# A change to a kernel

A Trainium2 kernel in raw Bass. Each change is traced through the code before it is run; then its result is given, and at the end why.

## The inputs

From the reference program:

~~~python
D_MODEL = 1024
BATCH = 1
SEQ = 512
DEPTH = 2
HEAD_DIM = 64
N_Q_HEADS = 8
N_KV_HEADS = 2
ATTN_WIDTH = N_Q_HEADS * HEAD_DIM
KV_WIDTH = N_KV_HEADS * HEAD_DIM
LRU_HEADS = 4
LRU_WIDTH = LRU_HEADS * HEAD_DIM
CONV_GROUPS = 4
CONV_WIDTH = CONV_GROUPS * HEAD_DIM
MIX_WIDTH = ATTN_WIDTH + LRU_WIDTH + CONV_WIDTH
IN_SPLITS = (ATTN_WIDTH, KV_WIDTH, KV_WIDTH, LRU_WIDTH, LRU_WIDTH, CONV_WIDTH, CONV_WIDTH, CONV_WIDTH)
IN_PROJ_WIDTH = sum(IN_SPLITS)
WINDOW = 128
BLOCK = 128
LRU_CONV_K = 4
SHORT_CONV_K = 3
LRU_C = 8.0
D_FF = ((8 * D_MODEL // 3 + 127) // 128) * 128
N_SUBLAYERS = 3
N_MOD = 3 * N_SUBLAYERS
EPS = 1e-6
NEG_INF = -1e30
GRID_W = 64
CTX_LEN = 256
N_MIXERS = 4
QBLOCK = 128
ROPE_BASE = 10000.0
LN_EPS = 1e-5
RMS_EPS = 1e-6
NEG_INF_2 = -1e30
DEEPNORM_ALPHA = (2.0 * DEPTH) ** 0.25
DEEPNORM_BETA = (8.0 * DEPTH) ** -0.25
MLA_HEADS = 16
MLA_NOPE_DIM = 64
MLA_ROPE_DIM = 32
MLA_V_DIM = 64
MLA_Q_LORA = 384
MLA_KV_LORA = 256
NA_HEADS = 16
NA_ROWS = 8
def setup_inputs(seed=0):
    out = dict(first_inputs(seed))
    for name, value in second_inputs(seed + 1).items():
        if name != "x":
            out[name + "_2"] = value
    return out
def setup_inputs(seed=0):
    import zlib
    import numpy as np
    out = dict(_drawn_inputs(seed))
    spreads = {}
    factors = {'attn_sinks': 2.971,
     'lru_gate_a_b': 8.0,
     'lru_gate_x_b': 8.0,
     'g_final': 2.831,
     'ctx_2': 5.454,
     'ada_b_2': 8.0,
     'ffn_conv_b_2': 37.583,
     'mla_q_norm_2': 8.0,
     'mla_kv_norm_2': 8.0,
     'mla_w_qb_2': 4.497,
     'na_rpb_2': 64.0}
    for name, (base, spread) in spreads.items():
        noise = np.random.default_rng([zlib.crc32(name.encode()), seed]).standard_normal(out[name].shape)
        drawn = base * np.exp(spread * noise) if base else spread * noise
        out[name] = jnp.asarray(drawn.astype(out[name].dtype))
    for name, factor in factors.items():
        out[name] = (out[name] * factor).astype(out[name].dtype)
    return out
~~~

## The kernel

This version passes the check below. Parts that the changes do not touch are left out, as marked.

~~~python
import numpy as np
import concourse.bass as bass
from concourse import mybir
F32 = mybir.dt.float32
F32R = mybir.dt.float32r
ACT = mybir.ActivationFunctionType
ALU = mybir.AluOpType
AX_X = mybir.AxisListType.X
ds = bass.ds
P = 128
D = 1024
S = 512
C = 256
KD = D // P
DEPTH = 2
FF = 2816
FC = FF // P
# ... lines 18 to 23 left out
G_ALL = G_ADA + DEPTH * ADA_PANELS
CTX_COL = 2 * G_ALL
MOD_COLS = CTX_COL + 2 * DEPTH * ADA_PANELS
# ... lines 27 to 31 left out
T = C + S
NH = 16
PER = 4
LQ, LKV, NOPE, ROPE = 384, 256, 64, 32
DQ = NOPE + ROPE
GRID, NA_ROWS, NA_COLS, QC, KC_ = 64, 8, 16, 16, 32
ROWS = S // GRID
# ... lines 39 to 42 left out
        self.at = {}
# ... lines 44 to 48 left out
class Chain:
    def __init__(self, eng, sem):
        self.eng, self.sem, self.n = eng, sem, 0
    def step(self, ins):
        ins.then_inc(self.sem, 1)
        self.n = self.n + 1
        return self.n
    def wait(self, value):
        self.eng.wait_ge(self.sem, value)
    def link(self, ins):
        self.wait(self.step(ins))
    def loop(self, count, per, body, unroll=0):
        for i in range(unroll):
            body(i, i == count - 1)
        if unroll == count:
            return
        start = self.n - unroll * per
        if count > unroll + 1:
            with self.eng.Fori(unroll, count - 1) as i:
                self.n = start + i * per
                body(i, False)
        self.n = start + (count - 1) * per
        body(count - 1, True)
        assert self.n == start + count * per, (self.n - start - (count - 1) * per, per)
# ... lines 73 to 100 left out
def gu_step(w, half, norm_first, gemv, conv=None, N=S, ctx=False):
    k0, n = HALVES[half]
    wp = weight_panels(w)
    return dict(kind="gu", iters=n // 2, shapes=[(KD, 2 * P)] * 2, n=n, wait_h=norm_first, gemv=gemv, conv=conv, k0=k0, N=N, ctx=ctx,
                dma=lambda i, j: [(None, wp[:, :, ds((j if conv is None else 1 - j) * FF + k0 * P + (i * 2 if j else i) * (P if j else 2 * P), 2 * P)])],
                totals=dict(g_read=n // 2, product=n // 2, hid_hi=n // 2, hid_lo=n // 2,
                            g_affine=n // 2 if conv is not None else 0, g_conv=n // 2 if conv is not None else 0,
                            u_affine=n // 2 if conv is not None else 0))
SUMS = {None: {}, "ln": {}, "square": dict(squared=KD, square_summed=1), "mean": dict(mean_summed=1)}
HT = S // 2
def tail_of(step):
# ... lines 112 to 123 stand in the diff
def mods_of(l):
    m, cm = (lambda k: 2 * G_ADA + l * 2 * ADA_PANELS + k * KD), (lambda k: CTX_COL + l * 2 * ADA_PANELS + k * KD)
    return mods_step(G_ADA + (l + 1) * ADA_PANELS, [(m(0), m(6), m(0)), (cm(0), cm(6), m(0))], None,
                     plus=[(m(1), None), (m(4), None), (cm(1), None), (cm(4), None)])
def plan_block2(a, col, last_dn):
    steps = []
    for l in range(DEPTH):
        m = lambda k: 2 * G_ADA + l * 2 * ADA_PANELS + k * KD
        cm = lambda k: CTX_COL + l * 2 * ADA_PANELS + k * KD
        wo = weight_panels((a["mla_w_o_2"] if l == 0 else a["na_w_o_2"])[0])
        w_gu, w_dn = a["ffn_w_in_2"][l], a["ffn_w_out_2"][l]
# ... lines 135 to 162 left out
def mla_in_step(a):
# ... lines 164 to 169 left out
    return dict(kind="mla_in", iters=1, shapes=[(KD, hi - lo) for lo, hi in spans] + [(KD, P)],
                dma=dma,
                totals=dict(low_out=4, low_sq=5, low_sum=2, low_dev=2, low_full=5, low_hi=5, low_lo=5,
                            pe_rot=1, pe_key=1, rope_in=48))
def mla_step(a):
# ... lines 175 to 184 left out
    return dict(kind="mla", iters=n, shapes=[(3, PER * DQ), (2, PER * P)], dma=dma,
                totals=dict(fill_made=11 * n, fill_out=11 * n, q_rot=n,
# ... lines 187 to 192 left out
def na_step(a):
    w = weight_panels(a["na_w_qkv_2"][0])
    def dma(i, j):
        kind, n = NA_PANELS[j]
# ... lines 197 to 200 left out
    return dict(kind="na", iters=1, shapes=[(KD, 2 * P)] * len(NA_PANELS), dma=dma,
                totals=dict(fill_made=na_made(32), fill_out=33, bias_in0=PER // 2 * n * 16 * ROWS, bias_in1=PER // 2 * n * 16 * ROWS,
# ... lines 203 to 220 left out
    kind, n = part[0], part[1]
# ... lines 222 to 226 left out
def norm_step(mode, A, B=None, N=S, ctx=False, dst="h", then=None, fused=False):
    tot = {}
    if mode != "mod_h":
        tot.update(deviation=1)
    if mode == "ln_x":
        tot.update(centred=KD)
    if mode != "mod_h" and not (fused and mode != "ln_x"):
        tot.update(SUMS["square"])
    if mode == "ln_x" and not fused:
        tot.update(SUMS["mean"])
    if mode in ("rms_x", "ln_x"):
        tot.update(x_new=KD)
    if mode in ("rms_h", "mod_h") or then:
        tot.update(h_full=KD, h_hi=KD, h_ready=KD)
    return dict(kind="norm", mode=mode, A=A, B=B, N=N, ctx=ctx, dst=dst, then=then, fused=fused, totals=tot)
# ... lines 242 to 245 left out
        tot.update(half_used=1, half_added=1, squared=2 * n, square_summed=2)
    if g is not None:
        tot.update(x_new=KD)
    return dict(kind="rms", then=then, tail=tail, mods=mods, g=g, totals=tot)
def ln_step(tail, A, B, then):
    tot = dict(half_used=1, half_added=1, mean_summed=2, centred=2 * KD, squared=2 * KD, square_summed=2, deviation=2, r_made=2, r_spread=2,
               h_full=2 * KD, h_hi=2 * KD, h_ready=2 * KD, r_kept=2, x_scaled=KD, x_kept=KD)
    if tail["ctx_gate"] is not None:
        tot.update(ctx_used=1)
    return dict(kind="ln", tail=tail, A=A, B=B, then=then, totals=tot)
def end_step(tail, A, B):
    return dict(kind="end", tail=tail, A=A, B=B,
                totals=dict(half_used=1, half_added=1, mean_summed=2, centred=2 * KD, squared=2 * KD, square_summed=2, deviation=2, r_made=2, r_spread=2,
                            x_scaled=2 * KD, x_new=2 * KD, o_tr=4, o_out=4))
def mods_step(need, lo, hi, plus=(), half=()):
    return dict(kind="mods", need=need, spans=[(lo, hi, lo)] if isinstance(lo, int) else lo, plus=plus, half=half, totals={})
def plan_block1(a, col):
    steps = [dict(kind="load", totals=dict(row_tile=7, row_col=7, x_tr=KD, x_in=KD, c_act=1, squared=KD, square_summed=2)),
             dict(kind="prologue", gemvs=range(PROLOGUE), totals={})]
    M = 2 * MOD_PANELS
    for l in range(DEPTH):
        m = lambda k: l * M + k * KD
        gn = lambda s: col["g_norm"] + (l * 3 + s) * KD
        w_gu, w_dn = (a["w_ffn1_gu"][l], a["w_ffn2_gu"][l]), (a["w_ffn1_down"][l], a["w_ffn2_down"][l])
        free = [(8, 14, 18, 23), (55, 61, 65, 70)][l]
        before = steps[-1] if l else None
# ... lines 272 to 281 stand in the diff
                  mixer_step(a, l, [range(27, 32), range(74, 78)][l]),
                  proj_step(mixer_out_dma(a["w_out"][l]), m(5), [range(32, 36), range(78, 81)][l], sums="square", order=MIX_ORDER)]
        steps += [rms_step((m(7), m(6)), steps[-1], mods_step(l * MOD_PANELS + 36, m(6), m(9), plus=[(m(7), gn(2))], half=[m(8)]))]
        free = [(36, 42, 46, 51), (81, 87, 91, None)][l]
        steps += [gu_step(w_gu[1], 0, True, free[0]),
                  dn_step(w_dn[1], 0, m(8), free[1]),
# ... lines 288 to 295 stand in the diff
MIX_SUMS = (2, 4, 6, 7)
MIX_GEMVS = (0, 2, 3, 5)
GATE_BANKS = ((4, 5), (3, 7))
MIX_ORDER = (4, 5, 0, 1, 2, 6, 7, 3)
def mixer_step(a, l, gemvs):
# ... lines 301 to 312 left out
    return dict(kind="mixer", iters=1, shapes=[(KD, 2 * P)] * 8, dma=dma, l=l, gemvs=list(gemvs), w=a["w_in"][l],
                totals=dict(in_evac=13, mix_fill=5, lconv=2, gates_mm=2, gates_r=2, gates_i=2, lru_t=1, lru_m=1, lru_q=1, lru_a=1, lru_s=1, v_turned=1, v_in=1,
# ... lines 315 to 325 left out
def build(nc, a, out):
    rows = vector_rows(a)
    col, at = {}, 0
# ... lines 329 to 334 left out
    PLAN = plan_block1(a, col)
    PLAN = PLAN + plan_block2(a, col, PLAN[-1])
    n_panels, n_gemvs, raw_count = 0, 0, [0, 0]
    for st in PLAN:
# ... lines 339 to 353 left out
    streams = [st for st in PLAN if st["shapes"]]
    for st, following in zip(streams, streams[1:] + [None]):
        st["following"] = following
    for before, st in zip(PLAN, PLAN[1:]):
        st["pre"] = before if before["kind"] in ("rms", "ln") else None
    totals = Counts()
    for st in PLAN:
# ... lines 361 to 365 left out
    def sb(name, shape, dt=F32, at=None):
        size = 4 * int(np.prod(shape[1:]))
        off = place[0] if at is None else at
        if at is None:
            place[0] += -(-size // 32) * 32
        assert base + off + size <= nc.sbuf_usable_end, (name, base + off + size, nc.sbuf_usable_end)
        return nc.alloc_sbuf_tensor_at(name, shape, dt, offset=base + off)
    x = sb("x", [P, KD * S])
    hc_at = place[0]
    hc = sb("hc", [P, KD * C])
    h_at = place[0]
    h_hi = sb("h_hi", [P, KD * S], F32R)
# ... lines 378 to 394 left out
    modc = sb("modc", [P, MOD_COLS])
    colv = sb("colv", [P, row_tiles * P])
    c_col = sb("c_col", [P, 3 * KD])
    ident = sb("ident", [P, P])
    mean_m = sb("mean_m", [P, P])
    ones = sb("ones", [P, 1])
# ... lines 401 to 406 stand in the diff
    x_out = sb("x_out", [P, 4, D], at=hid)
    mq = sb("mq", [P, 4, S], at=hid)
    mk = sb("mk", [P, S], at=hid + 8192)
# ... lines 410 to 417 left out
    att_t = sb("att_t", [P, 2, 8, P], at=spare)
# ... lines 419 to 436 left out
    c0_hi = sb("c0_hi", [P, KD * C], F32R, at=g_raw_at)
    c0_lo = sb("c0_lo", [P, KD * C], F32R, at=g_raw_at + 8192)
# ... lines 439 to 465 left out
    nk = sb("nk", [P, 2, T], at=g_raw_at + 4096)
# ... lines 467 to 478 left out
    ps_all = nc.alloc_psum_tensor("ps_all", [P, 8, S], F32)
    ps_g, ps_u, ps_d = ps_all[:, 0:2, :], ps_all[:, 2:4, :], ps_all[:, 4:6, :]
# ... lines 481 to 490 left out
    sem = {n: nc.alloc_semaphore(n) for n in names}
# ... lines 492 to 515 left out
    def w_view(t, slot, shape):
        nk, n = shape
# ... lines 518 to 531 left out
    def part_view(t, st, j, part):
        nk = st["shapes"][j][0] // 2
# ... lines 534 to 541 left out
    def _(sp):
        def load_panel(st, i, j):
# ... lines 544 to 546 left out
            for where, ap in parts:
                dst = w_view(raw, j % 2, st["shapes"][j])
                if where and where[0] == "cols":
                    dst = dst[:, :, where[1]:where[1] + where[2]]
                elif where and where[0] == "k":
                    dst = dst[where[3]:where[4], where[1]:where[2], :]
# ... lines 553 to 581 left out
        for st in PLAN:
# ... lines 583 to 596 left out
                sp.wait_ge(sem["down1"], b["down1"])
# ... lines 598 to 616 left out
                sp.wait_ge(sem["h_ready"], b["h_ready"])
# ... lines 618 to 620 left out
            elif st["kind"] == "na":
                def biases(i, pair):
                    if i:
                        sp.wait_ge(sem["bias_made"], b["bias_made"] + i * 16 - 8 * (1 - pair))
                    for g in range(2):
                        h = PER * i + 2 * pair + g
                        for row in range(ROWS):
                            dst = bias_w[pair][row * QC:(row + 1) * QC, g, :, :].rearrange("q m n -> q (m n)")
# ... lines 629 to 637 left out
                sp.wait_ge(sem["h_ready"], b["h_ready"])
# ... lines 639 to 655 left out
            elif st["shapes"] and st["kind"] in ("gu", "dn", "proj", "mla"):
                def one(i, g, loaded=False):
# ... lines 658 to 665 left out
                            sp.wait_ge(sem["h_ready"], b["h_ready"])
# ... lines 667 to 698 left out
    def _(pool):
# ... lines 700 to 705 left out
        def split_lo(target):
# ... lines 707 to 716 left out
            nk = st["shapes"][j][0]
# ... lines 718 to 723 left out
        def h_low(b, n, k, N, full, to):
            hi, lo = to
            pool.wait_ge(sem["h_hi"], b["h_hi"] + n + 1)
            nc.gpsimd.tensor_tensor(lo[:, k * N:(k + 1) * N], full, hi[:, k * N:(k + 1) * N].bitcast(F32),
                                    ALU.subtract).then_inc(sem["h_ready"], 1)
        split_lo((streams[0], 0, 0))
        split_lo((streams[0], 0, 1))
        for st in PLAN:
# ... lines 732 to 737 left out
            elif st["kind"] == "mixer":
                for j in range(7):
                    split_lo(ahead(st, 0, j, True))
                for n, k in enumerate(MIX_ORDER):
                    pool.wait_ge(sem["h_hi"], b["h_hi"] + n + 1)
                    hi, lo = mix_rows(k)
                    nc.gpsimd.tensor_tensor(lo, mixed(k), hi.bitcast(F32), ALU.subtract).then_inc(sem["h_ready"], 1)
# ... lines 745 to 759 left out
            elif st["kind"] == "na":
# ... lines 761 to 777 left out
                for u in range(NA_ALL):
# ... lines 779 to 783 left out
                    if u >= 25:
                        h_low(b, u - 25, u - 25, S, on_lat[:, u - 25, :], (h_hi, h_lo))
                h_low(b, KD - 1, KD - 1, S, on_lat[:, KD - 1, :], (h_hi, h_lo))
# ... lines 787 to 798 stand in the diff
            name = tail_name(tail)
            if h == 0:
                act.wait_ge(sem["half_added"], b["half_added"] + 1)
# ... lines 802 to 808 left out
        def high(n):
            h, k = n // KD, n % KD
            act.wait_ge(sem["h_full"], b["h_full"] + n + 1)
            c0 = st["then"][1] + k
            nc.scalar.activation(h_hi[:, half(k, h)], scaled[:, n % 2, :], ACT.Identity, bias=modc[:, c0:c0 + 1]).then_inc(sem["h_hi"], 1)
# ... lines 814 to 829 left out
    def ln_act(st, b, act, split_hi):
        tail = st["tail"]
        square_of = squares.rearrange("p k n -> p (k n)")
        def square(n):
# ... lines 834 to 839 left out
        def high(n):
            h, k = n // KD, n % KD
            act.wait_ge(sem["h_full"], b["h_full"] + n + 1)
            nc.scalar.activation(h_hi[:, half(k, h)], scaled[:, n % 2, :], ACT.Identity, bias=lbs_col[:, k:k + 1]).then_inc(sem["h_hi"], 1)
# ... lines 844 to 861 left out
    def end_act(st, b, act):
        square_of = squares.rearrange("p k n -> p (k n)")
        c_b = st["B"]
        def square(n):
# ... lines 866 to 875 left out
        def rows_out(t):
            act.wait_ge(sem["o_tr"], b["o_tr"] + t + 1)
            nc.scalar.activation(x_out[:, t, :].rearrange("p (c n) -> p c n", c=2), ps_all[:, row_banks[t]:row_banks[t] + 2, :], ACT.Copy).then_inc(sem["o_out"], 1)
# ... lines 879 to 893 left out
    def mixer_act(st, b, act, split_hi):
# ... lines 895 to 915 left out
        def gate(m, to, bias, done):
# ... lines 917 to 944 left out
            nc.scalar.activation(mix_rows(k)[0], mixed(k), ACT.Copy).then_inc(sem["h_hi"], 1)
# ... lines 946 to 1114 left out
    def na_act(st, b, act, split_hi):
# ... lines 1116 to 1150 left out
        def copy(u):
# ... lines 1152 to 1154 left out
            nc.scalar.activation(half_nt(u, 0), ps_all[:, 4, :].rearrange("p (u q) -> p u q", q=HD), ACT.Copy).then_inc(sem["copied0"], 1)
# ... lines 1156 to 1159 left out
        def high(k):
            act.wait_ge(sem["s_kept"], b["s_kept"] + k + 1)
            nc.scalar.activation(h_hi[:, k * S:(k + 1) * S], on_lat[:, k, :], ACT.Copy).then_inc(sem["h_hi"], 1)
# ... lines 1163 to 1184 left out
    def _(act):
        ch = Chain(act, sem["act_chain"])
# ... lines 1187 to 1230 left out
        def norm_high(st, k):
            b, N = st["base"], st["N"]
            act.wait_ge(sem["h_full"], b["h_full"] + k + 1)
            nc.scalar.activation(dst_of(st)[0][:, k * N:(k + 1) * N], full_t[:, k % 2, 0:N], ACT.Copy).then_inc(sem["h_hi"], 1)
        for st in PLAN:
# ... lines 1236 to 1238 left out
            if st["kind"] == "load":
# ... lines 1240 to 1247 left out
                    nc.scalar.activation(x[:, k * S:(k + 1) * S], ps_g[:, k % 2, :], ACT.Copy).then_inc(sem["x_in"], 1)
                act.wait_ge(sem["x_in"], KD)
                for k in range(KD):
# ... lines 1251 to 1260 stand in the diff
                    if "squared" in st["totals"]:
                        for n in ("x_in", "down0", "down1", "proj0", "proj1", "x_new"):
                            if b[n] and st["mode"] != "ln_x":
                                act.wait_ge(sem[n], b[n])
                        if b["h_ready"]:
                            act.wait_ge(sem["h_ready"], b["h_ready"])
# ... lines 1267 to 1276 left out
                if "h_hi" in st["totals"]:
                    for k in range(KD):
                        act.wait_ge(sem["h_full"], b["h_full"] + k + 1)
                        nc.scalar.activation(dst_of(st)[0][:, k * N:(k + 1) * N], full_t[:, k % 2, 0:N], ACT.Copy).then_inc(sem["h_hi"], 1)
# ... lines 1281 to 1286 left out
            elif st["kind"] == "gu":
# ... lines 1288 to 1290 left out
                def high(i):
                    act.wait_ge(sem["product"], pr + i + 1)
                    nc.scalar.activation(hid_hi[:, ds(i * (2 * N), 2 * N)].rearrange("p (c n) -> p c n", c=2), prod_t[:, :, 0:N],
                                         ACT.Copy).then_inc(sem["hid_hi"], 1)
                def one(i, last):
# ... lines 1296 to 1306 left out
                    act.wait_ge(sem["product"], pr + i)
# ... lines 1308 to 1310 left out
                    else:
                        wc, bc = st["conv"]
                        for c in range(2):
                            cc = st["k0"] + i * 2 + c
                            ins = nc.scalar.activation(gate_t[:, c, 0:N], ps_g[:, c, 0:N], ACT.Identity,
                                                       scale=colv[:, ds(wc + 2 * FC + st["k0"] + FC + c + i * 2, 1)], bias=colv[:, ds(bc + FC + st["k0"] + c + i * 2, 1)])
# ... lines 1317 to 1322 left out
                        for c in range(2):
                            ins = nc.scalar.activation(prod_t[:, c, 0:N], ps_u[:, c, 0:N], ACT.Identity,
                                                       scale=colv[:, ds(wc + 2 * FC + st["k0"] + c + i * 2, 1)], bias=colv[:, ds(bc + st["k0"] + c + i * 2, 1)])
# ... lines 1326 to 1328 left out
                if inner:
                    act.wait_ge(sem["h_ready"], inner["base"]["h_ready"])
                    for k in range(KD):
                        norm_squares(inner, k)
                ch.loop(st["iters"], 0, one, unroll=1 if st["ctx"] else 0)
                if st["ctx"]:
                    high(st["iters"] - 1)
            elif st["kind"] in ("dn", "proj"):
# ... lines 1337 to 1342 stand in the diff
                            break
                        if update and j == 0:
                            for c in range(2):
# ... lines 1346 to 1348 left out
                        split_hi(ahead(st, i, j, last))
                        if inner and inner["ctx"]:
                            for k in range(4 * i + 2 * j - 6, 4 * i + 2 * j - 4) if (1, 1) <= (i, j) <= (3, 0) else ():
# ... lines 1352 to 1357 stand in the diff
                            act.wait_ge(sem[f"{name}{j}"], b[f"{name}{j}"] + i + 1)
                            for c in range(per):
                                w = ds(i * (2 * per * N) + (j * per + c) * N, N)
                                nc.scalar.activation(squares.rearrange("p k n -> p (k n)")[:, w], v[:, w], ACT.Square).then_inc(sem["squared"], 1)
                    if inner and inner["ctx"] and i == 0:
                        norm_deviation(inner)
                if inner and inner["ctx"]:
# ... lines 1365 to 1371 stand in the diff
                mla_in_act(st, b, act, split_hi)
            elif st["kind"] == "mla":
                mla_act(st, b, act, split_hi)
            elif st["kind"] == "na":
                na_act(st, b, act, split_hi)
            elif st["kind"] == "gather":
                act.wait_ge(sem["s_kept"], b["s_kept"])
                for k in range(KD):
                    nc.scalar.activation(h_hi[:, k * S:(k + 1) * S], (o_lat if st["ctx"] else on_lat)[:, k, :], ACT.Copy).then_inc(sem["h_hi"], 1)
                if st["ctx"]:
                    for k in range(KD):
                        nc.scalar.activation(oc_hi[:, k * C:(k + 1) * C], o_ctx[:, k, :], ACT.Copy).then_inc(sem["h_hi"], 1)
    def mixer_pe(st, b, pe, reduce_gemv, triple, first_panel):
# ... lines 1385 to 1402 left out
        def fill(f):
# ... lines 1404 to 1406 left out
            rows_of(ps_all[:, 2 + f % 2, :], j, c).then_inc(sem["panel_used" if c else "mix_fill"], 1)
# ... lines 1408 to 1457 left out
        rows_of(ps_u[:, 1, :], 1, 1).then_inc(sem["panel_used"], 1)
# ... lines 1459 to 1481 left out
    def mla_in_pe(st, b, pe, triple, first_panel, sum_half, spread_half):
        def sums(n):
# ... lines 1484 to 1497 left out
                pe.wait_ge(sem["h_ready"], st["pre"]["base"]["h_ready"])
                pe.wait_ge(sem["down1"], b["down1"])
# ... lines 1500 to 1664 left out
    def na_pe(st, b, pe, triple, sum_squares):
# ... lines 1666 to 1739 left out
        for f, bank in enumerate(NA_BANKS):
            if f in (0, 4):
                pe.wait_ge(sem["h_ready"], b["h_ready"] - (0 if f else KD))
# ... lines 1743 to 1760 left out
    def _(pe):
        def reduce_gemv(g, i=0, slot=0):
# ... lines 1763 to 1765 left out
            for h in range(2):
                part = lambda t: accs[slot][:, t, h * P:(h + 1) * P]
                if g < G_ADA:
                    ins = nc.tensor.matmul(ps_mod[:, ds(2 * g + h + i * 2, 1)], part(0), ones[:, :], start=True, stop=True)
                else:
# ... lines 1771 to 1776 stand in the diff
                if b["deviation"]:
                    pe.wait_ge(sem["deviation"], b["deviation"])
            for j in range(2):
                if st["sums"] == "mean":
                    pe.wait_ge(sem[f"{name}{j}"], b[f"{name}{j}"] + i + 1)
                for c in range(per):
                    k = j * per + c
                    if st["sums"] == "square":
                        pe.wait_ge(sem["squared"], b["squared"] + i * (2 * per) + k + 1)
                    buf = squares.rearrange("p k n -> p (k n)") if st["sums"] == "square" else src(st)[0]
                    ins = nc.tensor.matmul(ps_s[:, 0:N], mean_m[:, :], buf[:, ds(i * (2 * per * N) + k * N, N)],
                                           start=(isinstance(i, int) and i == 0 and k == 0), stop=(last and k == 2 * per - 1))
            if last:
                ins.then_inc(sem["square_summed" if st["sums"] == "square" else "mean_summed"], 1)
# ... lines 1791 to 1821 left out
        def rms_pe(st):
# ... lines 1823 to 1833 left out
            dn = tail["kind"] == "dn"
# ... lines 1835 to 1837 left out
            for h in range(2):
                if h and dn:
                    pe.wait_ge(sem["down0"], b["down0"])
# ... lines 1841 to 1898 left out
        def end_pe(st):
            b, tail = st["base"], st["tail"]
            nk = tail["nk"]
            pe.wait_ge(sem["w_split_lo"], tail["p0"] + 2 * tail["iters"])
            pe.wait_ge(sem["down1"], b["down1"] - 1)
# ... lines 1904 to 1913 left out
                        pe.wait_ge(sem["down0"], b["down0"])
# ... lines 1915 to 1922 left out
            pe.wait_ge(sem["down1"], b["down1"])
# ... lines 1924 to 1953 left out
        def first_panel(st, banks, j=0):
# ... lines 1955 to 1957 left out
            for h in range(2):
                for k in range(KD):
# ... lines 1960 to 1962 left out
                    pe.wait_ge(sem["h_hi"], nb["h_hi"] + n + 1)
# ... lines 1964 to 1967 left out
                    pe.wait_ge(sem["h_ready"], nb["h_ready"] + n + 1)
# ... lines 1969 to 1986 left out
        for st in PLAN:
            b = st["base"]
            kind = st["kind"]
            if kind == "load":
# ... lines 1991 to 1994 left out
                for t in range(row_tiles):
# ... lines 1996 to 1998 left out
                    nc.tensor.transpose(ps_d[:, t % 2, 0:n], row_in[0:n, t, :], ident[0:n, 0:n]).then_inc(sem["row_tile"], 1)
            elif kind == "prologue":
                for n, g in enumerate(st["gemvs"]):
                    reduce_gemv(g, slot=n % 2)
                    for k in range(2 * n - 2, 2 * n) if 1 <= n <= 4 else ():
# ... lines 2004 to 2007 left out
                        for t in range(4):
                            ins = nc.tensor.transpose(ps_g[:, k % 2, t * P:(t + 1) * P], x_rows[:, t, k * P:(k + 1) * P], ident[:, :])
                        ins.then_inc(sem["x_tr"], 1)
                    for k in range(3 * n - 15, min(3 * n - 12, KD)) if n >= 5 else ():
                        pe.wait_ge(sem["squared"], k + 1)
                        for t in range(4):
                            ins = nc.tensor.matmul(stats[t // 2][:, t % 2:t % 2 + 1], squares[:, k, t * P:(t + 1) * P], mean_m[:, 0:1],
# ... lines 2015 to 2029 stand in the diff
                ln_pe(st)
            elif kind == "end":
                end_pe(st)
            elif kind == "norm" and (st.get("late") or st.get("inside")):
                continue
            elif kind == "norm" and st["mode"] != "mod_h":
                if "mean_summed" in st["totals"]:
# ... lines 2037 to 2039 left out
                if "squared" in st["totals"]:
                    sum_squares(st)
            elif kind == "gu":
                N, p0 = st["N"], st["p0"]
                inner = st.get("inner")
                def one(i, last):
                    for j, bank in enumerate((ps_g, ps_u)):
                        if st["ctx"]:
# ... lines 2048 to 2055 stand in the diff
                        if st["pre"] and isinstance(i, int) and i == 0 and j == 0:
                            first_panel(st, [bank[:, c, :] for c in range(2)]).then_inc(sem["panel_used"], 1)
                            continue
                        for k in range(KD):
                            if st["wait_h"] and j == 0 and not st["pre"]:
                                pe.wait_ge(sem["h_ready"], b["h_ready"] - KD + k + 1)
# ... lines 2062 to 2064 left out
                            m = [t[:, k * N:(k + 1) * N] for t in ((c1_hi, c1_lo) if st["ctx"] else (h_hi, h_lo))]
# ... lines 2066 to 2080 left out
            elif kind == "dn":
                N, p0, nk = st["N"], st["p0"], st["nk"]
                inner = st.get("inner")
                def one(i, last):
                    for j in range(2):
# ... lines 2086 to 2091 left out
                        for k in range(nk):
                            if j == 0 and k % 2 == 0:
                                pe.wait_ge(sem["hid_lo"], b["hid_lo"] - (nk - k) // 2 + 1)
                            if st["ctx"] and k == nk // 2:
# ... lines 2096 to 2098 left out
                            ins = triple(ps_d[:, j, 0:N], whi[:, k, :], wlo[:, k, :], *m, k == 0, k == nk - 1)
                        ins.then_inc(sem["panel_used"], 1)
                        if st["sums"] in ("square", "ln") and last:
                            break
                    if st["gemv"] is not None:
                        reduce_gemv(st["gemv"], i)
# ... lines 2105 to 2114 stand in the diff
                    sums_of(st, b, 0, "down")
                    with pe.Fori(2, st["iters"]) as i:
                        one(i, False)
                        sums_of(st, b, i - 1, "down")
                    sums_of(st, b, st["iters"] - 1, "down", True)
            elif kind == "proj":
                p0 = st["p0"]
                def one(i, gemvs):
                    for j, bank in enumerate((ps_g, ps_u)):
# ... lines 2124 to 2127 left out
                        for n, k in enumerate(() if tail else st["order"]):
                            if i == 0 and j == 0:
                                made = KD if st["ctx_gate"] is None else 2 * KD
                                pe.wait_ge(sem["h_ready"], b["h_ready"] - made + n + 1)
# ... lines 2132 to 2137 left out
                        if st["ctx_gate"] is not None:
                            pe.wait_ge(sem["h_ready"], b["h_ready"])
# ... lines 2140 to 2171 left out
        for c0, g0 in st["plus"]:
# ... lines 2173 to 2177 left out
        for c0 in st["half"]:
            v = modc[:, c0:c0 + KD]
            ch.link(nc.vector.tensor_scalar(v, v, 0.5, None, ALU.mult))
    def rms_dve(st, b, dve, ch):
        V = nc.vector
        tail = st["tail"]
        scale, shift = st["then"]
        def add_half(h):
# ... lines 2186 to 2188 left out
            else:
                dve.wait_ge(sem["panel_used"], tail["p0"] + 2 * tail["iters"])
# ... lines 2191 to 2197 left out
        def full(n):
# ... lines 2199 to 2203 left out
            if n >= 2:
                dve.wait_ge(sem["h_ready"], b["h_ready"] + n - 1)
            s_ = gs_col[:, k:k + 1] if st["g"] is not None else modc[:, scale + k:scale + k + 1]
            V.scalar_tensor_tensor(scaled[:, n % 2, :], x[:, half(k, h)], s_, stats[h][:, 0:HT], ALU.mult, ALU.mult).then_inc(sem["h_full"], 1)
        def low_part(n):
            h, k = n // KD, n % KD
            dve.wait_ge(sem["h_hi"], b["h_hi"] + n + 1)
            V.scalar_tensor_tensor(h_lo[:, half(k, h)], scaled[:, n % 2, :], modc[:, shift + k:shift + k + 1], h_hi[:, half(k, h)].bitcast(F32),
                                   ALU.add, ALU.subtract).then_inc(sem["h_ready"], 1)
# ... lines 2213 to 2240 left out
    def ln_dve(st, b, dve, ch):
        V = nc.vector
        tail = st["tail"]
        scale, shift = (modc[:, c0:c0 + KD] for c0 in st["then"])
# ... lines 2245 to 2253 left out
                ins = V.scalar_tensor_tensor(v, ps_all[:, (2, 4)[h], c * HT:(c + 1) * HT], modc[:, tail["gate"] + k:tail["gate"] + k + 1], v, ALU.mult, ALU.add)
# ... lines 2255 to 2271 left out
                dve.wait_ge(sem["h_ready"], b["h_ready"] + n - 1)
            V.scalar_tensor_tensor(scaled[:, n % 2, :], x[:, half(k, h)], lgs_col[:, k:k + 1], ln_stats[h][:, 0:HT], ALU.mult, ALU.mult).then_inc(sem["h_full"], 1)
        def low_part(n):
            h, k = n // KD, n % KD
            dve.wait_ge(sem["h_hi"], b["h_hi"] + n + 1)
            V.scalar_tensor_tensor(h_lo[:, half(k, h)], scaled[:, n % 2, :], lbs_col[:, k:k + 1], h_hi[:, half(k, h)].bitcast(F32),
                                   ALU.add, ALU.subtract).then_inc(sem["h_ready"], 1)
# ... lines 2279 to 2314 left out
            V.scalar_tensor_tensor(v, ps_all[:, 2 + h, 0:HT], modc[:, tail["gate"] + KD - 1:tail["gate"] + KD], v, ALU.mult, ALU.add).then_inc(sem["down1" if h else "half_added"], 1)
# ... lines 2316 to 2319 left out
                dve.wait_ge(sem["down1" if h else "half_added"], b["down1"] if h else b["half_added"] + 1)
# ... lines 2321 to 2354 left out
        ins = nc.vector.tensor_tensor(squares[:, 0, :], squares[:, 0, :], squares[:, k, :], ALU.add)
# ... lines 2356 to 2469 left out
        N, p0 = st["N"], st["p0"]
        wc, bc = st["conv"]
        V = nc.vector
        for half, (ready, t_, ps, off) in enumerate((("g_affine", gate_t, ps_g, FC), ("u_affine", prod_t, ps_u, 0))):
# ... lines 2474 to 2591 left out
    def _(dve):
        ch = Chain(dve, sem["dve_chain"])
        def gemv(g, slot=0, i=0, count=None, ahead=0):
# ... lines 2595 to 2627 left out
        def inner_new(st, k):
# ... lines 2629 to 2633 left out
            if k >= 2:
                dve.wait_ge(sem["h_ready"], b["h_ready"] + k - 1)
            dve.wait_ge(sem["x_new"], b["x_new"] + k + 1)
            nc.vector.tensor_scalar(full_t[:, k % 2, 0:N], v, at(modc, st["then"][0]), at(modc, st["then"][1]), ALU.mult, ALU.add).then_inc(sem["h_full"], 1)
        def inner_low(st, k):
            b, N = st["base"], st["N"]
            dve.wait_ge(sem["h_hi"], b["h_hi"] + k + 1)
            nc.vector.tensor_tensor(h_lo[:, k * N:(k + 1) * N], full_t[:, k % 2, 0:N], h_hi[:, k * N:(k + 1) * N].bitcast(F32),
                                    ALU.subtract).then_inc(sem["h_ready"], 1)
        n_gemv = [0, 0]
        for st in PLAN:
# ... lines 2645 to 2663 left out
            elif kind == "norm":
# ... lines 2665 to 2667 left out
                A = lambda k: cols_of[:, st["A"] + k:st["A"] + k + 1]
                B = lambda k: cols_of[:, st["B"] + k:st["B"] + k + 1]
# ... lines 2670 to 2677 left out
                for k in range(KD):
# ... lines 2679 to 2686 left out
                    if "h_full" in st["totals"]:
                        if b["h_ready"] + k >= 2:
                            dve.wait_ge(sem["h_ready"], b["h_ready"] + k - 1)
                        scale, shift, given = A(k), None if st["B"] is None else B(k), unit
                        if st["then"]:
                            dve.wait_ge(sem["x_new"], b["x_new"] + k + 1)
                            scale, shift = (modc[:, c0 + k:c0 + k + 1] for c0 in st["then"])
                            given = v
                        nc.vector.tensor_scalar(full_t[:, k % 2, 0:N], given, scale, shift, ALU.mult, ALU.add).then_inc(sem["h_full"], 1)
                if "x_new" in st["totals"]:
                    dve.wait_ge(sem["x_new"], b["x_new"] + KD)
            elif kind == "gu":
# ... lines 2699 to 2701 left out
                def one(i, last):
# ... lines 2703 to 2709 left out
                    other = ps_u[:, :, 0:N] if st["conv"] is None else prod_t[:, :, 0:N]
                    nc.vector.tensor_tensor(prod_t[:, :, 0:N], gate_t[:, :, 0:N], other, ALU.mult).then_inc(sem["product"], 1)
# ... lines 2712 to 2715 left out
                if st.get("inner"):
                    centre(st["inner"])
                ch.loop(st["iters"], per_g + (7 if st["conv"] is not None else 0), one)
                if per_g:
                    n_gemv[0] += 16 * st["iters"]
# ... lines 2721 to 2727 stand in the diff
                def one(i, last):
                    if update:
                        ln_update(update, i, dve)
                    if per_g:
                        gemv(st["gemv"], 0, i, start0 + 16 + i * 16)
                    for j in range(2):
# ... lines 2734 to 2737 left out
                        nc.vector.scalar_tensor_tensor(v, ps_d[:, j, 0:N], modc[:, ds(st["gate"] + j + i * 2, 1)], v, ALU.mult, ALU.add).then_inc(sem[f"down{j}"], 1)
# ... lines 2739 to 2741 left out
                            for k in range(4 * i + 2 * j - 6, 4 * i + 2 * j - 4) if (1, 1) <= (i, j) <= (3, 0) else ():
                                inner_new(inner, k)
                        elif inner:
# ... lines 2745 to 2750 stand in the diff
                        for k in range(2 * i, 2 * i + (1 if last else 2)):
                            if k:
                                presum(st, b, dve, ch, k)
                    if inner and inner["ctx"] and last:
                        dve.wait_ge(sem["h_full"], inner["base"]["h_full"] + KD)
                        ch.link(nc.vector.tensor_scalar(hc[:, :], hc[:, :], ALPHA, None, ALU.mult))
# ... lines 2757 to 2762 left out
                if st["sums"] == "square":
                    for i in range(st["iters"]):
                        one(i, i == st["iters"] - 1)
                else:
# ... lines 2767 to 2772 stand in the diff
                p0 = st["p0"]
                def one(i, last):
                    gemvs = half_of(st["gemvs"], i)
                    for j, bank in enumerate((ps_g, ps_u)):
                        for g in (gemvs[:2], gemvs[2:])[j]:
                            slot = gemv_slot(st, g)
                            n_gemv[slot] += 16
                            gemv(g, slot, 0, n_gemv[slot])
                        if st["sums"] in ("square", "ln") and last and j == 1:
# ... lines 2782 to 2785 left out
                            ins = nc.vector.scalar_tensor_tensor(v, bank[:, c, :], modc[:, ds(st["gate"] + 2 * j + c + i * 4, 1)], v, ALU.mult, ALU.add)
# ... lines 2787 to 2796 left out
                for j in range(2):
                    dve.wait_ge(sem[f"proj{j}"], b[f"proj{j}"] + st["iters"] - (1 if st["sums"] in ("square", "ln") and j else 0))
            elif kind == "alpha":
                dve.wait_ge(sem["h_full"], b["h_full"])
# ... lines 2801 to 2827 left out
    half = ROPE // 2
# ... lines 2829 to 2860 left out
~~~

## The check

Each version is built for the chip and then run in the instruction-level simulator with its race detector on. The run must end, and the outputs must be finite and agree with the reference within bounds. A version can fail by a data race, a semaphore race, a deadlock, NaN or inf, wrong values, a read of memory that it has not written, or a refusal by the build. The simulator fills memory that was never written with NaN and refuses most reads of bytes that still belong to an earlier tile.

## Change 1, to the kernel above

~~~diff
--- before.py
+++ after.py
@@ -112,12 +112,16 @@
     return [KD - 1] if step["kind"] == "dn" else [KD - 2, KD - 1]
 def squares_before_tail(n):
     return dict(squared=KD - n, pre_summed=1)
-def dn_step(w, half, gate, gemv, N=S, ctx=False, sums=None):
+def ctx_in_of(i, j):
+    n = 2 * i + j
+    return (0,) if n == 0 else (1, 2) if n == 1 else (n + 1,) if n < KD - 1 else ()
+def dn_step(w, half, gate, gemv, N=S, ctx=False, sums=None, turns_rows=False, ctx_in=None):
     k0, nk = HALVES[half]
     wp = weight_panels(w)
-    return dict(kind="dn", iters=KD // 2, shapes=[(nk, P)] * 2, nk=nk, gate=gate, gemv=gemv, N=N, ctx=ctx, sums=sums,
+    return dict(kind="dn", iters=KD // 2, shapes=[(nk, P)] * 2, nk=nk, gate=gate, gemv=gemv, N=N, ctx=ctx, sums=sums, turns_rows=turns_rows, ctx_in=ctx_in,
                 dma=lambda i, j: [(None, wp[:, k0:k0 + nk, ds(j * P + i * (2 * P), P)])],
-                totals=dict(down0=KD // 2, down1=KD // 2, **(squares_before_tail(1) if sums == "square" else SUMS[sums])))
+                totals=dict(down0=KD // 2, down1=KD // 2, **(squares_before_tail(1) if sums == "square" else SUMS[sums]),
+                            **(dict(hc_tr=KD // 2, hc_in=KD // 2) if turns_rows else {}), **(dict(h_full=KD, h_hi=KD, h_ready=KD) if ctx_in else {})))
 def proj_step(dma, gate, gemvs=(), ctx_gate=None, sums=None, order=tuple(range(KD))):
     return dict(kind="proj", iters=2, shapes=[(KD, 2 * P)] * 2, gate=gate, gemvs=list(gemvs), ctx_gate=ctx_gate, sums=sums, order=order, N=S, ctx=False,
                 dma=dma, totals=dict(proj0=2, proj1=2, **(squares_before_tail(2) if sums == "square" else SUMS[sums])))
@@ -272,10 +276,7 @@
         steps += [rms_step((m(1), m(0)), before, mods_step(l * MOD_PANELS + 8, m(0), m(2), plus=[(m(1), gn(0))])),
                   gu_step(w_gu[0], 0, True, free[0]),
                   mods_step(l * MOD_PANELS + 12, m(2), m(3), half=[m(2)]),
-                  dn_step(w_dn[0], 0, m(2), free[1])]
-        if l == 0:
-            steps += [dict(kind="context", totals=dict(hc_tr=KD, hc_in=KD))]
-        steps += [
+                  dn_step(w_dn[0], 0, m(2), free[1], turns_rows=l == 0),
                   gu_step(w_gu[0], 1, False, free[2]),
                   dn_step(w_dn[0], 1, m(2), free[3], sums="square")]
         steps += [rms_step((m(4), m(3)), steps[-1], mods_step(l * MOD_PANELS + 24, m(3), m(6), plus=[(m(4), gn(1))])),
@@ -288,8 +289,8 @@
                   gu_step(w_gu[1], 1, False, free[2]),
                   ]
         if l == DEPTH - 1:
-            steps += [mods_of(0), norm_step("mod_h", CTX_COL + KD, CTX_COL, N=C, ctx=True, dst="c0")]
-        steps += [dn_step(w_dn[1], 1, m(8), free[3], sums="square")]
+            steps += [mods_of(0)]
+        steps += [dn_step(w_dn[1], 1, m(8), free[3], sums="square", ctx_in=(CTX_COL + KD, CTX_COL) if l == DEPTH - 1 else None)]
     return steps
 MIX_PANELS = ("lx", "kv", "q0", "q1", "sc", "sx", "lg", "sb")
 MIX_FILLS = ((0, 1), (2,), (3,), (4, 5), (6,), (7,), (8,), (9,))
@@ -401,6 +402,7 @@
     eps = sb("eps", [P, 2])
     spare = place[0]
     r_sb = sb("r_sb", [P, S], at=spare + 8192)
+    ctx_t = sb("ctx_t", [P, 2, C], at=spare + 8192)
     row_in = sb("row_in", [P, row_tiles, P], at=hid)
     x_rows = sb("x_rows", [P, 4, D], at=hid + 4096)
     c_rows = sb("c_rows", [P, 2, D], at=g_raw_at + 8192)
@@ -787,12 +789,15 @@
             elif st["kind"] in ("gu", "dn", "proj", "mla"):
                 inner = st.get("inner")
                 context = st["kind"] == "dn" and inner and inner["ctx"]
+                ctx_in = st.get("ctx_in")
                 def one(i, last):
                     for j in range(len(st["shapes"])):
                         split_lo(ahead(st, i, j, last))
+                        for k in ctx_in_of(i, j) if ctx_in else ():
+                            h_low(b, k, k, C, ctx_t[:, k % 2, :], (c0_hi, c0_lo))
                         for k in range(4 * i + 2 * j - 6, 4 * i + 2 * j - 4) if context and (1, 1) <= (i, j) <= (3, 0) else ():
                             h_low(inner["base"], k, k, C, full_t[:, k % 2, 0:C], dst_of(inner))
-                Chain(pool, sem["pool_chain"]).loop(st["iters"], 0, one, unroll=st["iters"] if context else 0)
+                Chain(pool, sem["pool_chain"]).loop(st["iters"], 0, one, unroll=st["iters"] if context or ctx_in else 0)
     def rms_act(st, b, act, split_hi_part):
         tail = st["tail"]
         def square(h):
@@ -1251,10 +1256,6 @@
                     nc.scalar.activation(squares[:, k, :], x[:, k * S:(k + 1) * S], ACT.Square).then_inc(sem["squared"], 1)
                 split_hi((streams[0], 0, 0))
                 split_hi((streams[0], 0, 1))
-            elif st["kind"] == "context":
-                for k in range(KD):
-                    act.wait_ge(sem["hc_tr"], k + 1)
-                    nc.scalar.activation(hc[:, k * C:(k + 1) * C], ps_u[:, k % 2, 0:C], ACT.Copy).then_inc(sem["hc_in"], 1)
             elif st["kind"] == "norm":
                 buf, N = src(st)
                 if st["mode"] != "mod_h":
@@ -1337,6 +1338,7 @@
                 N, name, per = st["N"], {"dn": "down", "proj": "proj"}[st["kind"]], KD // 2 // st["iters"]
                 v = src(st)[0]
                 inner, update = st.get("inner"), st.get("update")
+                ctx_in, turns_rows = st.get("ctx_in"), st.get("turns_rows")
                 def one(i, last):
                     for j in range(len(st["shapes"])):
                         if st["sums"] in ("square", "ln") and last and j == 1:
@@ -1352,6 +1354,13 @@
                                 norm_high(inner, k)
                         elif inner:
                             norm_high(inner, 2 * i + j)
+                        for k in ctx_in_of(i, j) if ctx_in else ():
+                            act.wait_ge(sem["h_full"], b["h_full"] + k + 1)
+                            nc.scalar.activation(c0_hi[:, k * C:(k + 1) * C], ctx_t[:, k % 2, :], ACT.Copy).then_inc(sem["h_hi"], 1)
+                        if turns_rows and j and isinstance(i, int) and i == 0:
+                            for k in range(KD // 2):
+                                act.wait_ge(sem["hc_tr"], b["hc_tr"] + k + 1)
+                                nc.scalar.activation(hc[:, 2 * k * C:(2 * k + 2) * C], ps_all[:, k, :], ACT.Copy).then_inc(sem["hc_in"], 1)
                         if st["sums"] == "square":
                             if b["h_ready"]:
                                 act.wait_ge(sem["h_ready"], b["h_ready"])
@@ -1365,7 +1374,7 @@
                     act.wait_ge(sem["h_ready"], inner["base"]["h_ready"])
                     for k in range(KD):
                         norm_squares(inner, k)
-                ch.loop(st["iters"], 0, one, unroll=st["iters"] if inner else 0)
+                ch.loop(st["iters"], 0, one, unroll=st["iters"] if inner or ctx_in else 1 if turns_rows else 0)
             elif st["kind"] == "mixer":
                 mixer_act(st, b, act, split_hi)
             elif st["kind"] == "mla_in":
@@ -1771,6 +1780,15 @@
                     nc.tensor.matmul(ps_mod[:, ds(2 * g + h + i * 2, 1)], part(0), ones[:, :], start=True, stop=True)
                     ins = nc.tensor.matmul(ps_mod[:, ds(CTX_COL + 2 * (g - G_ADA) + h + i * 2, 1)], part(1), ones[:, :], start=True, stop=True)
             ins.then_inc(sem["gemv_reduced"], 1)
+        def turn_rows(b):
+            pe.wait_ge(sem["c_rows_in"], 16)
+            pe.wait_ge(sem["product"], b["product"])
+            for k in range(KD):
+                for t in range(2):
+                    at = (k % 2) * C + t * P
+                    ins = nc.tensor.transpose(ps_all[:, k // 2, at:at + P], c_rows[:, t, k * P:(k + 1) * P], ident[:, :])
+                if k % 2:
+                    ins.then_inc(sem["hc_tr"], 1)
         def sums_of(st, b, i, name, last=False):
             N, per = st["N"], KD // 2 // st["iters"]
             if isinstance(i, int) and i == 0:
@@ -2015,15 +2033,6 @@
                                                    start=(k == 0 and t % 2 == 0), stop=(k == KD - 1 and t % 2 == 1))
                             if k == KD - 1 and t % 2:
                                 ins.then_inc(sem["square_summed"], 1)
-            elif kind == "context":
-                pe.wait_ge(sem["c_rows_in"], 16)
-                pe.wait_ge(sem["product"], b["product"])
-                for k in range(KD):
-                    if k >= 2:
-                        pe.wait_ge(sem["hc_in"], k - 1)
-                    for t in range(2):
-                        ins = nc.tensor.transpose(ps_u[:, k % 2, t * P:(t + 1) * P], c_rows[:, t, k * P:(k + 1) * P], ident[:, :])
-                    ins.then_inc(sem["hc_tr"], 1)
             elif kind == "rms":
                 rms_pe(st)
             elif kind == "ln":
@@ -2048,8 +2057,8 @@
                             pe.wait_ge(sem["w_part_lo"], p0 + i * 2 + j + 1 - ctx_first)
                         else:
                             pe.wait_ge(sem["w_split_lo"], p0 + i * 2 + j + 1)
-                        if st is streams[2] and j == 1:
-                            pe.wait_ge(sem["hc_in"], KD)
+                        if st is streams[2]:
+                            pe.wait_ge(sem["hc_in"], KD // 2)
                         read = ("g_read", "product")[j]
                         pe.wait_ge(sem[read], b[read] + i)
                         whi, wlo = (w_view(t, j, st["shapes"][j]) for t in (w_hi, w_lo))
@@ -2105,10 +2114,12 @@
                     if inner and inner["ctx"] and i == 0:
                         pe.wait_ge(sem["centred"], inner["base"]["centred"] + KD)
                         sum_squares(inner)
+                    if st["turns_rows"] and isinstance(i, int) and i == 0:
+                        turn_rows(b)
                 if inner and inner["ctx"]:
                     sum_means(inner)
                 if st["sums"] != "mean":
-                    Chain(pe, None).loop(st["iters"], 0, one, unroll=st["iters"] if inner and inner["ctx"] else 0)
+                    Chain(pe, None).loop(st["iters"], 0, one, unroll=st["iters"] if inner and inner["ctx"] else 1 if st["turns_rows"] else 0)
                 else:
                     one(0, False)
                     one(1, False)
@@ -2721,7 +2732,7 @@
             elif kind == "dn":
                 N, p0 = st["N"], st["p0"]
                 buf, _ = src(st)
-                inner = st.get("inner")
+                inner, ctx_in = st.get("inner"), st["ctx_in"]
                 per_g = 0 if st["gemv"] is None else (15 if G_ORDER[st["gemv"]] >= G_ADA else 8)
                 start0 = n_gemv[0]
                 update = st.get("update")
@@ -2745,6 +2756,11 @@
                             inner_new(inner, 2 * i + j)
                             if i or j:
                                 inner_low(inner, 2 * i + j - 1)
+                        for k in ctx_in_of(i, j) if ctx_in else ():
+                            if k >= 2:
+                                dve.wait_ge(sem["h_ready"], b["h_ready"] + k - 1)
+                            scale, shift = (modc[:, c0 + k:c0 + k + 1] for c0 in ctx_in)
+                            nc.vector.tensor_scalar(ctx_t[:, k % 2, :], hc[:, k * C:(k + 1) * C], scale, shift, ALU.mult, ALU.add).then_inc(sem["h_full"], 1)
                         if st["sums"] in ("square", "ln") and last:
                             break
                     if st["sums"] == "square":
@@ -2767,6 +2783,8 @@
                     ch.loop(st["iters"], per_g, one, unroll=st["iters"] if inner else 0)
                 if per_g:
                     n_gemv[0] += 16 * st["iters"]
+                if ctx_in:
+                    dve.wait_ge(sem["h_ready"], b["h_ready"] + KD)
                 for j in range(2):
                     dve.wait_ge(sem[f"down{j}"], b[f"down{j}"] + st["iters"] - (1 if st["sums"] in ("square", "ln") and j else 0))
             elif kind == "proj":
~~~

### Trace

1. The diff, in order.
   - `ctx_in_of` maps (i, j) to context chunks.
   - `dn_step` gains `turns_rows` (totals hc_tr=4, hc_in=4) and `ctx_in` (h_full, h_hi, h_ready of 8 each).
   - The plan drops the `context` step and the `mod_h` norm; the first dn turns rows, and block 1's last dn makes c0.
   - `ctx_t` [P,2,256] fp32 is placed at spare+8192.
   - Pool gets `h_low` calls from `ctx_t` and full unroll.
   - ACT loses the context branch, gains c0_hi copies and four hc copies, and unrolls.
   - PE gets `turn_rows` on banks 0–3. `streams[2]` waits hc_in ≥ 4 at both j.
   - DVE gets the affine into `ctx_t` and a closing h_ready wait.

2. Coverage of `ctx_in_of`. n=0 gives (0), n=1 gives (1,2), n=2 gives (3), n=3 gives (4), n=6 gives (7), and n=7 gives (). All 8 chunks come in order. ACT breaks at `last and j == 1`, which is n=7, where nothing is due. DVE breaks only after its j=0 block of i=3, so chunk 7 is issued. Pool has no break and has nothing at n=7. The three engines agree with the total of 8.

3. Unrolling and types. `ctx_in_of(i, j)` compares integers. DVE uses a Python loop for sums "square"; Pool and ACT use unroll=4 with `ctx_in`. For `turns_rows`, unroll=1 runs body(0), then Fori(1,3), then body(3). Both new sites test `isinstance(i, int) and i == 0`, so rows turn exactly once. `st["ctx_in"]` and `st["turns_rows"]` are read only in dn branches, where both keys exist.

4. Could `turn_rows` overwrite live PSUM? It writes `ps_all[:, k // 2, at:at+P]`: k=0 fills bank 0 columns 0–255, k=1 columns 256–511, and k=7 bank 3 columns 256–511. Banks 0–3 are ps_g and ps_u. `pe.wait_ge(sem["product"], b["product"])` covers every product of gu 0. Each product reads ps_u and the gate_t that ACT made from ps_g, so both readers are done. The dn itself uses ps_d, banks 4–5.

5. Does ACT read a bank while PE writes it? hc_tr rises after odd k, once both chunks of a bank are in, and TensorE's matmuls complete in program order. ACT waits `hc_tr + k + 1` and reads bank k while PE is already in bank k+1. The copy takes 512 columns into `hc[:, 2k*C:(2k+2)*C]`, also 512, with chunks 2k and 2k+1 in the right order. This matches the old layout of hc.

6. Next writer of banks 0–3: `streams` is gu, dn, gu, so `streams[2]` is gu half 1. Its first writes go to ps_g, formerly untouched by the context. The wait is now at both j for hc_in ≥ 4, and the total is 4, so it can be met and covers all banks.

7. Could the row turning hang? ACT blocks at (0,1) after `split_hi(ahead(...))`. PE reaches `turn_rows` after panels 0 and 1 and `reduce_gemv`. Panels 0 and 1 were split in the step before; the gemv depends on DVE and SP, and DVE's i=0 body needs panel_used and its own work. Nothing printed there needs ACT beyond the point where it stands. c_rows_in ≥ 16 comes from an SP load that is not printed; c_rows lies at g_raw_at+8192 and is only read earlier than before. The load's place is not visible.

8. Removed waits. The context branch took `c_rows_in` and `product`, both kept, and `hc_in ≥ k-1` for bank reuse, needless now that each bank is written once. Does DVE read hc after ACT wrote it? DVE has no direct hc_in wait, but PE waited hc_in before `streams[2]`'s panels, and DVE waits panel_used for the products and downs that follow. That chain orders it long before the last dn.

9. `ctx_t` reuse. DVE writes slot k%2 for k ≥ 2 after h_ready ≥ base+k-1. For k=2 that is base+1, so Pool's chunk 0 is finished, and Pool itself waited h_hi for chunk 0, so ACT's read is finished too. For k=7 it is base+6, which is chunk 5, the same slot. Both readers are covered.

10. Does n=1 stall, where DVE issues chunks 1 and 2? Chunk 2 needs h_ready base+1. Pool's h_low(0) sits after split_lo for panel (1,0); ACT's h_hi(0) sits after split_hi of the same panel. Both need only panel (0,0) used. DVE issued chunk 0 at n=0, so this drains. In the middle, n=3 issues chunk 4 against h_ready base+3, which is chunk 2, made by Pool at n=1.

11. Last trip: at n=6 ACT and Pool first split `ahead(st, 3, 0)`, the first panel of mla_in, then do chunk 7. If SP held that panel behind `sp.wait_ge(sem["h_ready"], b["h_ready"])` with mla_in's base, there would be a cycle, because that base now needs chunk 7. Such an SP wait is printed, but its branch and its place relative to the panel load are left out. No cycle follows from the printed lines.

12. modc and c0. `mods_of(0)` still precedes the dn and writes columns CTX_COL+KD and CTX_COL; its printed half-scaling goes through `ch.link`, the rest is left out. The DVE stream reads modc afterwards. c0_hi/c0_lo lie on g_raw. The last dn has gemv `None`, and the gu's gemv 91 precedes on DVE; ACT writes only after h_full, Pool only after h_hi. PE's mla_in waits `st["pre"]["base"]["h_ready"]`, a base that includes these 8.

13. h_ready has two incrementing engines, Pool here and DVE in the following rms. `dve.wait_ge(sem["h_ready"], b["h_ready"] + KD)` before DVE leaves the dn separates them, so each rms threshold keeps one meaning. It also frees `ctx_t` before rms work on DVE.

14. Bytes of `ctx_t`: 2·256·4 = 2048, exactly the size of `r_sb` at spare+8192, so the space limit is unmoved. att_t ends at spare+8192. Does ACT's concurrent `squares` write in this dn touch it? The addresses of squares, full_t, gate_t and prod_t are left out. ACT's square waits only h_ready at the dn's base, which would not protect `ctx_t` if they overlapped; the printed lines show no overlap. The Pool subtract has all operands in SBUF, which is legal for an engine barred from PSUM; ACT's copies read PSUM and write SBUF.

15. Weighing. Indices, counts, bank reuse and slot reuse close on printed lines. The riskiest new access is DVE's rewriting of `ctx_t` beside Pool and ACT, closed by `dve.wait_ge(sem["h_ready"], b["h_ready"] + k - 1)`. The unseen placement of squares and SP's order before mla_in leave some doubt, but neither amounts to a fault in the lines given. The forecast is that the version should pass.

Verdict before the run: it passes the check (chance of passing: 73 in 100).

### Result

The version passed the check. It also gave the right result on a Trainium2 chip.

## Why change 1 passed

A near version failed with a semaphore race:

~~~text
SemaphoreRace: DVE (I-28304) increments semaphore 142:h_ready from 120 to 121 and is not ordered after PE (I-14063)'s wait for it >= 120, which can be met by Pool (I-2519) (incremented it to 120) and also by this update: on hardware the wait may pass after either.
~~~

From that version to this one:

~~~diff
--- before.py
+++ after.py
@@ -2784,4 +2784,6 @@
                 if per_g:
                     n_gemv[0] += 16 * st["iters"]
+                if ctx_in:
+                    dve.wait_ge(sem["h_ready"], b["h_ready"] + KD)
                 for j in range(2):
                     dve.wait_ge(sem[f"down{j}"], b[f"down{j}"] + st["iters"] - (1 if st["sums"] in ("square", "ln") and j else 0))
~~~

`h_ready` is a count that both Pool and DVE raise. In the last dn, Pool's `h_low` adds 8, one for each chunk of `c0_lo`. In the step after it, DVE's `low_part` raises the same semaphore.

The tightest place is the boundary between them. `low_part` waits only on `h_hi`, which ACT raises. In `full`, the `h_ready` wait starts at `if n >= 2`. ACT's copy of chunk 7 into `c0_hi` does not show that Pool's subtraction of chunk 7 is finished. So DVE's first increment could stand in for Pool's last one, and a wait on the full count could pass before `c0_lo` is complete.

The near version lacks `dve.wait_ge(sem["h_ready"], b["h_ready"] + KD)`. Its message shows this pattern: PE waits for 120, Pool makes it 120, and an unordered DVE update makes it 121. The PE wait is likely `pe.wait_ge(sem["h_ready"], st["pre"]["base"]["h_ready"])` in `mla_in_pe`, and the DVE update likely the next step's first `low_part`.

With the line, DVE raises the count to 121 only once it has reached 120. An increment that a `>=` wait did not count races with it only when it is ordered neither after the wait nor after the increments that the wait counted; the line gives the second order. Inside the dn, `dve.wait_ge(sem["h_ready"], b["h_ready"] + k - 1)` protects only the two slots of `ctx_t`, and its last use reaches base+6.

The trace in hindsight. The forecast was right. Step 13 decided it: it named the two incrementing engines and the line that separates them, though it did not follow how DVE could get ahead through `h_hi`. Step 15 ranked the `ctx_t` slots as the riskiest instead.

Step 14 is false where it says "ACT's square waits only h_ready at the dn's base": before the Square, ACT also waits `sem[f"{name}{j}"]` for `b[f"{name}{j}"] + i + 1`. It is also false where it says "ACT's copies read PSUM and write SBUF": only the hc copies read PSUM, while the c0_hi copies read `ctx_t`, which is in SBUF. Step 12 speaks of half-scaling in `mods_of(0)`, but `mods_of` passes no `half`, so that loop does nothing there.

Steps 7, 11, 12 and 14 rested partly on left-out lines: the `c_rows` load, SP's order before mla_in, the rest of DVE's work for `mods_of(0)`, and the address of `squares`. The pass shows that none of them fails in the simulator; the chip gave the right result.

To carry over. When a change places one engine's increments of a shared counting semaphore, waited for with `>=`, right before a step in which another engine raises it, check that the next engine's first increment is ordered after the earlier increments, as by a wait for the full count, or after the waits that count them. A third engine's semaphore or a slot-reuse threshold may give neither order.
